# A change to a kernel

A Trainium2 kernel in Tile. Each change is traced through the code before it is run; then its result is given, and at the end why.

## The inputs

From the reference program:

~~~python
D_MODEL = 1024
BATCH = 1
SEQ = 256
DEPTH = 1
N_META = 16
CHUNK = 128
Q_BLOCK = 128
PAD = CHUNK - N_META
D_SSD = 2 * D_MODEL
SSD_HEAD_DIM = 64
H_SSD = D_SSD // SSD_HEAD_DIM
SSD_GROUPS = 4
D_STATE = 128
CONV_K = 4
CONV_DIM = D_SSD + 2 * SSD_GROUPS * D_STATE
H_ATT = 16
ATT_HEAD_DIM = 64
D_ATT = H_ATT * ATT_HEAD_DIM
N_COLS = D_SSD + CONV_DIM + H_SSD + D_ATT + 3 * D_ATT + H_ATT + 2 * D_MODEL
EPS = 1e-6
DEPTH_2 = 2
CONV_CH = 512
N_HEADS = 8
HEAD_DIM = 64
ATTN_CH = N_HEADS * HEAD_DIM
D_MIX = CONV_CH + ATTN_CH
D_IN = 2 * CONV_CH + 3 * ATTN_CH
CONV_K_2 = 31
GRID_W = 64
WIN_R = 8
WIN_C = 16
Q_CB = 16
N_CB = GRID_W // Q_CB
BAND_C = Q_CB + WIN_C
D_FF = 2816
N_EXPERTS = 8
TOP_K = 2
D_FF_EXPERT = 3584
MOE_BLK = 128
N_DENSE = (DEPTH_2 + 1) // 2
N_MOE = DEPTH_2 // 2
D_PLE = 256
LN_EPS = 1e-5
DEEPNORM_ALPHA = (2.0 * DEPTH_2) ** 0.25
DEEPNORM_BETA = (8.0 * DEPTH_2) ** -0.25
_drawn_inputs = setup_inputs
def setup_inputs(seed=0):
    out = dict(first_inputs(seed))
    for name, value in second_inputs(seed + 1).items():
        if name != "x":
            out[name + "_2"] = value
    return out
def setup_inputs(seed=0):
    import zlib
    import numpy as np
    out = dict(_drawn_inputs(seed))
    spreads = {}
    factors = {'b_in_2': 5.729,
     'conv_b_2': 5.953,
     'conv_ln_g_2': 7.331,
     'conv_ln_b_2': 14.11,
     'rpb_2': 64.0,
     'ple_gate_b_2': 25.535,
     'b_out_2': 3.403}
    for name, (base, spread) in spreads.items():
        noise = np.random.default_rng([zlib.crc32(name.encode()), seed]).standard_normal(out[name].shape)
        drawn = base * np.exp(spread * noise) if base else spread * noise
        out[name] = __import__('jax').numpy.asarray(drawn.astype(out[name].dtype))
    for name, factor in factors.items():
        out[name] = (out[name] * factor).astype(out[name].dtype)
    return out
~~~

## The kernel

This version passes the check below. Parts that the changes do not touch are left out, as marked.

~~~python
from contextlib import ExitStack
import numpy as np
import concourse.bass as bass
import concourse.tile as tile
from concourse import mybir
F32 = mybir.dt.float32
F32R = mybir.dt.float32r
BF16 = mybir.dt.bfloat16
I32 = mybir.dt.int32
AF = mybir.ActivationFunctionType
OP = mybir.AluOpType
AX = mybir.AxisListType
PSUM = bass.MemoryType.PSUM
P = 128
D = 1024
NT = 2
KD = 8
META = 16
TALL = META + NT * P
UNIT = 2048
HALVES = 2
RAW3 = 2
SCRATCH = 1024
CKB = 1
NEG = -1e30
EPS = 1e-6
LN_EPS = 1e-5
ALPHA = 4.0 ** 0.25
FF = 2816
KF = FF // P
NE = 8
FE = 3584
NJ = FE // 512
def _kt(w):
    k, n = w.shape
    return w.reshape(k // P, P, n).transpose(1, 0, 2)
def _flat(a):
    return np.ascontiguousarray(a).reshape(P, -1)
def _cols(w):
    return [_flat(_kt(w[:, c:c + 256])) for c in range(0, w.shape[1], 256)]
def _rows(w, width):
    n = UNIT // width
    out = []
    for c in range(0, w.shape[1], width):
        t = _kt(w[:, c:c + width])
        out += [_flat(t[:, k:k + n]) for k in range(0, t.shape[1], n)]
    return out
O_Z, O_XS, O_B, O_C, O_DT, O_ZA, O_Q, O_K, O_V, O_F, O_G = (
# ... lines 49 to 54 left out
    def xbc(g):
        return (_cols(np.concatenate([w_in[:, O_B + P * g:O_B + P * (g + 1)],
                                      w_in[:, O_C + P * g:O_C + P * (g + 1)]], 1))
                + _cols(w_in[:, O_XS + 512 * g:O_XS + 512 * (g + 1)]))
# ... lines 59 to 70 left out
def _stream_mix(w, wo, pw, pg):
    u = _rows(pw, D)
    for c in range(0, 512, 256):
        u += _cols(w[:, c:c + 256]) + _cols(w[:, 512 + c:768 + c])
    for c in range(0, 512, 256):
        u += _cols(w[:, 1024 + c:1280 + c]) + _cols(w[:, 1536 + c:1792 + c])
    u += _rows(w[:, 2048:], 512)
    o = _rows(wo, 512)
    u += [o[1], o[3], o[0], o[2]]
    u += _rows(pg, 512)
    return u
def _stream_ffn(w1, w3, w2):
    u = []
    for c in range(0, FF, 256):
        u += _cols(w1[:, c:c + 256]) + _cols(w3[:, c:c + 256])
    t = np.concatenate([_kt(w2[:, :512]), _kt(w2[:, 512:])], 1)
    return u + [_flat(t[:, k:k + 4]) for k in range(0, 2 * KF, 4)]
def _stream_moe(w1, w3, w2):
    out = np.empty((NE, 6 * NJ, P, UNIT), np.float32)
    for e in range(NE):
        for j in range(NJ):
            c = slice(512 * j, 512 * j + 512)
            out[e, 6 * j:6 * j + 6] = (_rows(w1[e][:, c], 512) + _rows(w3[e][:, c], 512)
                                       + _rows(w2[e][c], 512))
    return out
def _consts():
    i = np.arange(P)
    ident = np.eye(P)
    tri = (i[:, None] <= i[None, :]) * 1.0
    stri = (i[:, None] < i[None, :]) * 1.0
    caus = np.where(i[None, :] > i[:, None], NEG, 0.0)
    sgn = np.where(i < 32, 1.0, -1.0)[:, None]
    iota = np.tile(i[None, :], (P, 1))
    e = np.arange(8)
    less = np.tile(((e[None, :] < e[:, None]) * 1.0).reshape(1, 64), (P, 1))
    return np.concatenate([ident, tri, stri, caus, sgn, iota, less], 1).astype(np.float32)
_, C_TRI, C_STRI, C_CAUS, C_SGN, C_IOTA, C_LESS = 0, 128, 256, 384, 512, 513, 641
N_CONST = 705
def _rpb_index():
    t = np.arange(256)
    r, c = t // 64, t % 64
    dr = r[None, :] - r[:, None] + 7
    dc = np.clip(c[None, :] - c[:, None] + 15, 0, 30)
    lo = np.clip(c - 8, 0, 48)[:, None]
    outside = (c[None, :] < lo) | (c[None, :] >= lo + 16)
    return dr, np.where(outside, 31, dc)
def _per_part(v):
    return np.ascontiguousarray(v.reshape(-1, P).T)
# ... lines 119 to 128 left out
    bdf = np.zeros((P, 1), np.float32)
    bdf[:32, 0] = g["dt_bias"][0]
    bdf[32:48, 0] = g["fgate_bias"][0]
    a["cols1"] = np.concatenate(
        [bdf, _per_part(g["conv_b"][0])] + [_per_part(cw[t]) for t in range(4)]
        + [_per_part(g["gate_bias"][0])], 1)
    a["rows1"] = np.concatenate([g["norm_pre"][0], g["ssd_norm"][0], g["norm_post"][0],
                                 g["a_log"][0], g["d_skip"][0]])[None]
    a["ws2"], a["cols2"], a["rows2"], a["rpb"], a["pT"] = [], [], [], [], []
    dr, dc = _rpb_index()
    for l in range(2):
        a["ws2"] += _stream_mix(g["w_in_2"][l], g["w_out_2"][l], g["ple_w_2"][l], g["ple_gate_w_2"][l])
        if l == 0:
            a["ws2"] += _stream_ffn(g["ffn_w1_2"][0], g["ffn_w3_2"][0], g["ffn_w2_2"][0])
        a["cols2"].append(np.concatenate(
            [_per_part(g["b_in_2"][l])] + [_per_part(g["conv_w_2"][l][t]) for t in range(31)]
            + [_per_part(g[n][l]) for n in ("conv_b_2", "conv_ln_g_2", "conv_ln_b_2")], 1))
        a["rows2"].append(np.stack([g[n][l] for n in ("b_out_2", "ln1_g_2", "ln1_b_2", "ple_gate_b_2",
                                                     "ln2_g_2", "ln2_b_2")]))
        t = np.pad(g["rpb_2"][l], ((0, 0), (0, 0), (0, 1)), constant_values=NEG)[:, dr, dc].reshape(4, 2, NT, P, NT * P)
        a["rpb"].append(t.transpose(0, 3, 1, 2, 4).reshape(4, P, 1024))
        a["pT"].append(_kt(np.ascontiguousarray(g["p_2"][l, 0].T)))
    a["ws2"], a["cols2"], a["rows2"], a["rpb"], a["pT"] = (
        np.stack(a[n]) for n in ("ws2", "cols2", "rows2", "rpb", "pT"))
    a["rows_in"] = np.stack([g["ln_in_g_2"], g["ln_in_b_2"]])
    a["wm"] = _stream_moe(g["moe_w1_2"][0], g["moe_w3_2"][0], g["moe_w2_2"][0])
    a["wr"] = np.concatenate([_flat(_kt(g["w_router_2"][0])), _per_part(g["ln2_g_2"][1]), _per_part(g["ln2_b_2"][1])], 1)
    return a
R_PRE, R_SSD, R_POST, R_AL = 0, 1024, 3072, 4096
def _steps(order):
    return [(e, order[:i].count(e)) for i, e in enumerate(order)]
def _moe_order(steps):
    out = []
    for i in range(len(steps) + 1):
        if i < len(steps):
            out += [(steps[i][0], 6 * steps[i][1] + t) for t in ((0, 2, 1, 3) if steps[i][0] in TURNS else range(4))]
        if i:
            out += [(steps[i - 1][0], 6 * steps[i - 1][1] + t) for t in (4, 5)]
    return out
TURNS = (0, 1, 4, 5, 6, 7)
STEPS = _steps((0, 0, 0) + (4, 2, 0) * 4 + (4, 2) * 3 + (1, 5, 6) * NJ + (7, 3) * NJ)
EARLY = 12
WIDE = (1, 2, 3)
MORE = 5
SUMS = {2: "b", 4: "a", 5: "b", 6: "a", 7: "c", NE: "c"}
WHOLE = [a + i for a in (0, 52) for i in (1, 2, 3, 4, 15, 16)]
FIXED = [e for e, _ in _moe_order(STEPS)].index(4)
class Unit:
    def __init__(self, raw, parts, width):
        self.raw = raw.rearrange("p (k c) -> p k c", c=width)
        self.parts = [[t.rearrange("p (k c) -> p k c", c=width) for t in p] for p in parts]
        self.n = UNIT // width
    def __call__(self, k, c=slice(None)):
        i, k = divmod(k, self.n // len(self.parts))
        return [t[:, k, c] for t in self.parts[i]]
class Kern:
    def __init__(self, tc, ctx, A, nring=(4, 3)):
        self.tc, self.nc, self.A, self.ctx = tc, tc.nc, A, ctx
        nc = self.nc
        self.dram = ctx.enter_context(tc.tile_pool(name="dram", bufs=1, space=bass.MemoryType.DRAM))
        self.const = ctx.enter_context(tc.tile_pool(name="const", bufs=1))
        self.rawp = ctx.enter_context(tc.tile_pool(name="rawp", bufs=nring[0]))
        self.splp = ctx.enter_context(tc.tile_pool(name="splp", bufs=HALVES * nring[1]))
        self.small = ctx.enter_context(tc.tile_pool(name="small", bufs=2))
        self.ps = ctx.enter_context(tc.tile_pool(name="ps", bufs=1, space=PSUM))
        self.hold = ctx.enter_context(ExitStack())
        self.x1 = self.hold.enter_context(tc.tile_pool(name="hold", bufs=1, side="right")).tile([P, NT, D], F32, name="ha")
        self.raws, self.spls = [self.rawp] * nring[0], [self.splp] * (HALVES * nring[1])
        self.ahead, self.ready = 2, []
        self.srcs = [(A["ws"][i],) for i in range(A["ws"].shape[0])]
        self.srcs += [(A["ws2"][i], i not in WHOLE) for i in range(A["ws2"].shape[0])]
        if "wm" in A:
            self.srcs += [(A["wm"][0, u], e in WIDE) for e, u in _moe_order(STEPS)[:FIXED]]
    def load_ident(self):
        self.cst = self.const.tile([P, N_CONST], F32, name="cst")
        self.nc.scalar.dma_start(self.cst[:, :P], self.A["consts"][:, :P])
        self.ident = self.cst[:, :P]
    def load_consts(self):
        nc, c = self.nc, self.cst
        nc.sync.dma_start(c[:, P:], self.A["consts"][:, P:])
        self.tri = c[:, C_TRI:C_TRI + P]
        self.stri = c[:, C_STRI:C_STRI + P]
        self.sgn = c[:, C_SGN:C_SGN + 1]
        self.ones = self.const.tile([P, P], F32, name="ones")
        nc.gpsimd.memset(self.ones, 1.0)
        self.identb = self.const.tile([P, P], BF16, name="identb")
        nc.vector.tensor_copy(self.identb, self.ident)
        self.nidentb = self.const.tile([P, P], BF16, name="nidentb")
        nc.vector.tensor_scalar(self.nidentb, self.ident, -1.0, None, op0=OP.mult)
        self.causb = self.const.tile([P, P], BF16, name="causb")
# ... lines 219 to 221 left out
    def bank(self, shape, name):
        return self.ps.tile(shape, F32, name=name, bufs=2 if name == "tp" else 3)
    def prepare(self, src, split=True):
        nc = self.nc
        raw = self.next_of(self.raws).tile([P, UNIT], F32, name="raw")
        nc.sync.dma_start(raw, src)
        out, w = [], UNIT // HALVES
        for i in range(HALVES if split else 0):
            splp = self.next_of(self.spls)
            hi = splp.tile([P, w], F32R, name="whi")
            lo = splp.tile([P, w], F32R, name="wlo")
# ... lines 233 to 237 left out
    def next_of(self, pools):
        pools.append(pools.pop(0))
        return pools[-1]
    def rows_unit(self, width):
        while self.srcs and len(self.ready) <= self.ahead:
            self.ready.append(self.prepare(*self.srcs.pop(0)))
        return Unit(*self.ready.pop(0), width)
    def cols_unit(self):
        return self.rows_unit(256)
    def mm3(self, out, lhi, llo, rhi, rlo, start, stop):
        nc = self.nc
        nc.tensor.matmul(out, lhi, rhi, start=start, stop=False)
        nc.tensor.matmul(out, lhi, rlo, start=False, stop=False)
        nc.tensor.matmul(out, llo, rhi, start=False, stop=stop)
    def f_out(self, out, w, c, x, t0, t1):
        n = w.n
        for k in range(n):
            if w.parts:
                self.mm3(out, *w(k, slice(c, c + P)),
                         x[0][:, k, t0:t1], x[1][:, k, t0:t1], k == 0, k == n - 1)
            else:
                self.nc.tensor.matmul(out, w.raw[:, k, c:c + P], x[2][:, k, t0:t1], start=k == 0, stop=k == n - 1)
    def t_out(self, outs, w, k0, x, t0, kall):
        n = w.n
        for tb in range(NT):
            for k in range(n):
                kk = k0 + k
                s = slice(t0 + tb * P, t0 + (tb + 1) * P)
                self.mm3(outs[tb], x[0][:, kk, s], x[1][:, kk, s], *w(k),
                         kk == 0, kk == kall - 1)
    def t_jobs(self, jobs, x, t0=0):
        for tb in range(NT):
            s = slice(t0 + tb * P, t0 + (tb + 1) * P)
            for outs, w, ks in jobs:
                for k, kk, start, stop in ks:
                    if w.parts:
                        self.mm3(outs[tb], x[0][:, kk, s], x[1][:, kk, s], *w(k), start, stop)
                    else:
                        self.nc.tensor.matmul(outs[tb], x[2][:, kk, s], w.raw[:, k], start=start, stop=stop)
    def split(self, hi, lo, src):
        self.nc.scalar.copy(hi, src)
        self.nc.vector.tensor_sub(lo, src, hi.bitcast(F32))
    def rstd(self, v, n=P):
        nc = self.nc
        y, t, p = (self.small.tile([P, 2], F32, name="rs_" + c)[:n, :v.shape[1]] for c in "ytp")
        nc.vector.tensor_scalar(y.bitcast(I32), v.bitcast(I32), -0.5, 1597463007.0,
                                op0=OP.mult, op1=OP.add)
        def vyy():
            if v.shape[1] == 1:
                nc.vector.scalar_tensor_tensor(t, y, v, y, op0=OP.mult, op1=OP.mult)
            else:
                nc.vector.tensor_mul(t, y, v)
                nc.vector.tensor_mul(t, t, y)
# ... lines 291 to 298 left out
    def row(self, pool, src, off, n, name, bufs=None, eng=None):
        t = pool.tile([P, n], F32, name=name, bufs=bufs)
        ap = bass.AP(tensor=src.tensor, offset=src.offset + off, ap=[[0, P], [1, n]])
        (eng or self.nc.scalar).dma_start(t, ap)
        return t
    def all_rows(self, src, r0, n, c0, width):
        w = src.shape[1]
        return bass.AP(tensor=src.tensor, offset=src.offset + r0 * w + c0, ap=[[0, P], [w, n], [1, width]])
    def rms_scale(self, x, n, width, scr, eps):
        nc = self.nc
        ss = self.small.tile([P, 1], F32, name="ss")[:n]
        nc.scalar.activation(scr, x, AF.Square, accum_out=ss)
        v = self.small.tile([P, 1], F32, name="ssv")[:n]
        nc.vector.tensor_scalar(v, ss, 1.0 / width, eps, op0=OP.mult, op1=OP.add)
        return self.rstd(v, n)
    def first_block(self):
        tc, nc, A = self.tc, self.nc, self.A
        with ExitStack() as ctx:
            ph = ctx.enter_context(tc.tile_pool(name="b1", bufs=1))
            u = (ph.tile([P, KD, TALL], F32R, name="uhi"), ph.tile([P, KD, TALL], F32R, name="ulo"))
            self.cols1 = ph.tile([P, 137], F32, name="cols1")
            with tc.tile_pool(name="dts", bufs=1, side="right") as rp:
                wdf = rp.tile([P, KD * 48], F32, name="wdf")
                al = rp.tile([P, 64], F32, name="al")
# ... lines 323 to 326 left out
            with tc.tile_pool(name="ssd", bufs=1, side="right") as sp:
                af = self.x1.rearrange("p a b -> p (a b)").rearrange("p (k t) -> p k t", t=NT * P)
                with tc.tile_pool(name="att", bufs=1) as ap:
# ... lines 330 to 334 left out
                yp = ctx.enter_context(tc.tile_pool(name="yT", bufs=1))
                y = (yp.tile([P, 16, NT * P], F32R, name="yhi"), yp.tile([P, 16, NT * P], F32R, name="ylo"))
                p1 = yp.tile([P, KD, NT * P], F32, name="p1")
                self.hgb = yp.tile([P, 16], F32, name="hgb")
# ... lines 339 to 346 left out
            self.rowp = self.hold.enter_context(tc.tile_pool(name="rows", bufs=1, side="right"))
            self.hctx = self.ctx.enter_context(ExitStack())
            self.hp = self.hctx.enter_context(tc.tile_pool(name="hT", bufs=1, side="right"))
            self.ple_load(0)
            with tc.tile_pool(name="mrg", bufs=1, side="right") as mp:
                return self.b1_merge(mp, yp, u, y, af, p1)
    def b1_gate(self, j, half, u, dst):
        w = self.cols_unit()
        for e in range(2):
            m = 8 * half + 2 * j + e
            acc = self.bank([P, NT * P], "acc")
            self.f_out(acc, w, e * P, u, META, TALL)
            self.nc.scalar.activation(dst[e], acc, AF.Tanh, scale=0.5, bias=self.hgb[:, m:m + 1])
    def b1_norm(self, u, others):
        tc, nc, A = self.tc, self.nc, self.A
        with tc.tile_pool(name="nrm", bufs=1, side="right") as pool:
            xs = []
            self.load_ident()
            xm = pool.tile([META, D], F32, name="xm")
            for tb in range(NT):
                x = pool.tile([P, D], F32, name=f"x{tb}")
# ... lines 368 to 375 left out
            for x, n, c0 in xs:
                xn = pool.tile([P, D], F32, name="xn", bufs=3)[:n]
# ... lines 378 to 386 left out
    def b1_dt(self, sc, rp, u, raw, al):
        tc, nc, A = self.tc, self.nc, self.A
        N = 48
        dsk = sc.tile([P, 32], F32, name="dsk")
        nc.vector.tensor_scalar(dsk, al[:, 32:], 0.5, None, op0=OP.mult)
        abc = rp.tile([P, 32], F32, name="abc")
        nc.scalar.activation(abc, al[:, 0:32], AF.Exp)
        nc.vector.tensor_scalar(abc, abc, -1.0, None, op0=OP.mult)
        with tc.tile_pool(name="dt", bufs=1, side="right") as pool:
            hi = pool.tile([P, KD, N], F32R, name="wdfh")
            lo = pool.tile([P, KD, N], F32R, name="wdfl")
# ... lines 398 to 401 left out
            sb = pool.tile([N, 1], F32, name="sb")
            nc.vector.tensor_mul(sb, self.cols1[:N, 0:1], self.sgn[:N])
            t = {n: pool.tile([N, TALL], F32, name="dt_" + n) for n in ("x", "e", "z", "q", "p")}
# ... lines 405 to 419 left out
            spt = rp.tile([P, 3, N], F32, name="spt")
# ... lines 421 to 425 left out
        adt = rp.tile([P, 3, 32], F32, name="adt")
# ... lines 427 to 443 left out
        acs = rp.tile([P, 3, 32], F32, name="acs")
        tot = rp.tile([P, 2, 32], F32, name="tot")
        nck = rp.tile([P, 3, 16], F32, name="nck")
# ... lines 447 to 451 left out
        dd = sc.tile([P, 2, 32], F32, name="dd")
# ... lines 453 to 458 left out
        cdec = sc.tile([P, 32], F32, name="cdec")
        nc.scalar.activation(cdec, tot[:, 1], AF.Exp)
        ea = sc.tile([P, 2, 32], F32, name="ea")
        nc.scalar.activation(ea, acs[:, 1:], AF.Exp)
        nc.vector.tensor_scalar(ea, ea, 0.5, None, op0=OP.mult)
        dth = sc.tile([P, 2, 32], F32, name="dth")
        nc.vector.tensor_scalar(dth, spt[:, 1:, :32], 0.125, None, op0=OP.mult)
        nacs = sc.tile([P, 2, 32], F32, name="nacs")
        nc.vector.tensor_scalar(nacs, acs[:, 1:], -1.0, None, op0=OP.mult)
        self.s = dict(nacs=nacs, dd=dd, cdec=cdec, ea=ea, dth=dth, dsk=dsk)
        nckn = rp.tile([P, 3, 16], F32, name="nckn")
        nc.vector.tensor_scalar(nckn[:M, 0], nck[:M, 0], -1.0, None, op0=OP.mult)
        nc.vector.tensor_scalar(nckn[:, 1:], nck[:, 1:], -1.0, None, op0=OP.mult)
        self.future = sc.tile([P, P], F32, name="future")
        nc.vector.tensor_scalar(self.future, tri, -NEG, NEG, op0=OP.mult, op1=OP.add)
        self.racs = self.dram.tile([32, NT * P], F32, name="racs")
        self.rnck = self.dram.tile([16, TALL], F32, name="rnck")
        for src, dst, n, ck in ((nckn, self.rnck, 16, cks),
# ... lines 477 to 480 left out
            t = rp.tile([32, TALL], F32, name="rows", bufs=2)[:n, :ck[-1][1]]
            nc.vector.tensor_copy(t, tp[:n, :ck[-1][1]])
            nc.scalar.dma_start(dst, t)
    def conv_tile(self, sp, ps, m, out):
        nc, c = self.nc, self.cols1
        w = [c[:, 25 + 24 * t + m:26 + 24 * t + m] for t in range(4)]
        acc = sp.tile([P, TALL], F32, name="cacc", bufs=2)
        nc.scalar.activation(acc, ps, AF.Identity, bias=c[:, 1 + m:2 + m], scale=w[3])
        for d in (1, 2, 3):
            nc.vector.scalar_tensor_tensor(acc[:, d:], ps[:, :TALL - d], w[3 - d], acc[:, d:],
                                           op0=OP.mult, op1=OP.add)
        th = sp.tile([P, TALL], F32, name="cth", bufs=1)
        nc.scalar.activation(th, acc, AF.Tanh, scale=0.5)
        nc.vector.scalar_tensor_tensor(out, th, 1.0, acc, op0=OP.add, op1=OP.mult)
    def b1_xbc(self, sp, g, u):
        nc = self.nc
        cks = ((0, META), (META, META + P), (META + P, TALL))
        bc = sp.tile([P, 2, TALL], F32, name="bc", bufs=2)
# ... lines 499 to 503 left out
        bt = sp.tile([P, 2, P], F32, name="bt", bufs=2)
# ... lines 505 to 510 left out
        for j in range(4):
# ... lines 512 to 515 left out
            x = sp.tile([P, TALL], F32, name="xf", bufs=4)
            self.conv_tile(sp, acc, 4 * g + j, x)
            xf.append(x)
        xt = sp.tile([P, 3, 512], F32, name="xt", bufs=2)
# ... lines 520 to 526 left out
    def b1_z(self, sp, g, u):
        nc = self.nc
        zw = sp.tile([P, NT, 512], F32, name="zw", bufs=2)
        zp = [self.bank([P, 512], "acc") for _ in range(NT)]
        for k0 in (0, 4):
            w = self.rows_unit(512)
            self.t_out(zp, w, k0, u, META, KD)
        for tb in range(NT):
            nc.scalar.activation(zw[:, tb], zp[tb], AF.Tanh, scale=0.5)
            nc.vector.scalar_tensor_tensor(zw[:, tb], zw[:, tb], 1.0, zp[tb], op0=OP.add, op1=OP.mult)
        return zw
    def b1_ssd(self, sp, g, parts, zw, y):
# ... lines 539 to 543 left out
        def hb(t, n=P):
            return t[:n, hs][:, :, None].to_broadcast([n, 8, 64])
        def v8(t):
            return t.rearrange("p (h d) -> p h d", d=64)
        xw = sp.tile([P, 512], F32, name="xw", bufs=1)
        h = [sp.tile([P, 512], F32, name=f"h{c}") for c in range(2)]
# ... lines 550 to 553 left out
        xw = sp.tile([P, 512], F32, name="xw", bufs=1)
# ... lines 555 to 559 left out
        for c in (1, 2):
# ... lines 561 to 563 left out
            seg = sp.tile([P, 8, P], F32, name="seg", bufs=3)
# ... lines 565 to 569 left out
            xd = sp.tile([P, 512], F32, name="xd", bufs=2)
# ... lines 571 to 577 left out
            yt = sp.tile([P, 512], F32, name="yt", bufs=2)
            t1 = sp.tile([P, 512], F32, name="xw", bufs=1)
            t2 = sp.tile([P, 512], F32, name="xw", bufs=1)
# ... lines 581 to 592 left out
    def b1_qkv(self, ap, g, u):
        nc = self.nc
        cks = ((0, META), (META, META + P), (META + P, TALL))
        q = ap.tile([P, 2, 2, NT * P], F32, name="q", bufs=2)
        nc.gpsimd.memset(q[64:, :, 0], 0.0)
        nc.gpsimd.memset(q[:64, :, 1], 0.0)
        k = ap.tile([P, 2, TALL], F32, name="k", bufs=2)
        v = ap.tile([P, 2, TALL], F32, name="v", bufs=1)
        vt = ap.tile([P, 3, 256], F32, name="vt", bufs=2)
        z = ap.tile([P, 2, NT * P], F32, name="z", bufs=2)
# ... lines 603 to 626 left out
    def b1_att(self, ap, g, q, k, vt, z, a):
        nc = self.nc
        heads = [self.b1_logits(ap, g, hd, q, k) for hd in range(2)]
        for m in range(2):
# ... lines 631 to 634 left out
            pm = ap.tile([META, 2, NT, P], F32, name="pm", bufs=2)
            pts = []
            for e in range(2):
# ... lines 638 to 643 left out
                pts.append(ap.tile([P, 3, P], F32, name="pt", bufs=4))
# ... lines 645 to 659 left out
    def b1_logits(self, ap, g, hd, q, k):
        nc = self.nc
        m, e = divmod(hd, 2)
        if hd == 0:
            self.ck = ap.tile([P, 4, TALL], F32, name="ck", bufs=CKB)
# ... lines 665 to 667 left out
        for tb in range(NT):
# ... lines 669 to 672 left out
            L = ap.tile([P, TALL], F32, name="L", bufs=6)[:, :n]
            mx = self.small.tile([P, 1], F32, name="mx", bufs=4)
            nc.vector.tensor_tensor_reduce(out=L, in0=sp, in1=ck[:, :n], scale=1.0, scalar=3e38,
                                           op0=OP.add, op1=OP.min, accum_out=mx)
            sm = self.small.tile([P, 1], F32, name="smx", bufs=4)
# ... lines 678 to 682 left out
    def b1_merge(self, mp, yp, u, y, af, p1):
        tc, nc, A = self.tc, self.nc, self.A
        T = NT * P
        a = self.transposed()
        self.split(a[0], a[1], af)
        mhi = mp.tile([P, KD, T], F32R, name="mhi")
        mlo = mp.tile([P, KD, T], F32R, name="mlo")
# ... lines 690 to 694 left out
        gas = yp.tile([P, 4, T], F32, name="yhi")
# ... lines 696 to 708 left out
        outs = [[self.ps.tile([P, 512], F32, name="sm" if c * tb else "acc", bufs=3) for tb in range(NT)]
                for c in range(2)]
        gp = self.row(yp, A["rows1"], R_POST, D, "ylo", eng=nc.sync)
        xr = yp.tile([P, NT, D], F32, name="p1")
        for tb in range(NT):
            nc.sync.dma_start(xr[:, tb], A["x"][tb])
        ss = mp.tile([P, NT, 2], F32, name="ss2")
        scr = mp.tile([P, 512], BF16, name="scr")
# ... lines 717 to 726 left out
        with tc.high_priority():
            for tb in range(NT):
                v = self.small.tile([P, 1], F32, name="ssv")
# ... lines 730 to 739 left out
    def layer_norm(self, x, out, g, b, n=D, eps=LN_EPS):
        nc = self.nc
        k = n // 512
        st = self.small.tile([P, 2, 6], F32, name="lnst")
        for j in range(k):
            nc.vector.bn_stats(st[:, j], x[:, 512 * j:512 * j + 512])
        mv = self.small.tile([P, 2], F32, name="lnmv")
        nc.vector.bn_aggr(mv, st[:, :k].rearrange("p a b -> p (a b)"))
        v = self.small.tile([P, 1], F32, name="lnv")
# ... lines 749 to 757 left out
    def to_f(self, h, tb, hT):
        for q in range(2):
            tp = self.bank([P, 4, P], "tp")
            for k in range(4):
                self.nc.tensor.transpose(tp[:, k], h[:, (4 * q + k) * P:(4 * q + k + 1) * P], self.ident)
            hi, lo, whole = (t[:, 4 * q:4 * q + 4, tb * P:tb * P + P] for t in hT)
            self.nc.scalar.copy(whole, tp)
            self.split(hi, lo, tp)
    def rowk(self, src, off, name="row"):
        return self.row(self.rowp, src, off, D, "row", bufs=2)
    def second_block(self, hT, out):
        tc, nc = self.tc, self.nc
        keep = self.ctx.enter_context(tc.tile_pool(name="keep2", bufs=1))
        h, other = self.x1, keep.tile([P, NT, D], F32, name="hb")
        wr = keep.tile([P, KD * (NE + 2)], F32, name="wr")
        nc.scalar.dma_start(wr, self.A["wr"])
        self.gb = wr[:, KD * NE:]
        self.wr = tuple(keep.tile([P, KD, NE], F32R, name=n) for n in ("wrh", "wrl"))
# ... lines 776 to 785 left out
    def ple_load(self, l):
        T = NT * P
        pT = self.hp.tile([P, 2, T], F32, name="pT")
        self.nc.scalar.dma_start(pT, self.A["pT"][l])
        self.p = self.hp.tile([P, 2, T], F32R, name="phi"), self.hp.tile([P, 2, T], F32R, name="plo")
        self.split(*self.p, pT)
    def ple_prod(self, l):
        phi, plo = self.p
        self.pw = self.hp.tile([P, NT, D], F32, name="pw")
# ... lines 795 to 808 left out
    def transposed(self):
        return tuple(self.hp.tile([P, KD, NT * P], F32 if n == "hh" else F32R, name=n) for n in ("hhi", "hlo", "hh"))
    def mix(self, l, h, hT, h1):
        tc, nc, A = self.tc, self.nc, self.A
        T = NT * P
        self.ple_prod(l)
        with ExitStack() as ctx:
            mp = ctx.enter_context(tc.tile_pool(name="mix", bufs=1, side="right"))
            cl = mp.tile([P, 156], F32, name="cols2")
            nc.scalar.dma_start(cl, A["cols2"][l])
            rows = [self.rowk(A["rows2"], (6 * l + j) * D) for j in range(3)]
            hb = mp.tile([P, 8], F32, name="hb")
            nc.vector.tensor_scalar(hb[:, :4], cl[:, 4:8], 0.5, None, op0=OP.mult)
            nc.vector.tensor_scalar(hb[:, 4:], cl[:, 8:12], 0.125, None, op0=OP.mult)
            u = mp.tile([P, 4, T + 30], F32, name="u")
            nc.gpsimd.memset(u[:, :, :15], 0.0)
            nc.gpsimd.memset(u[:, :, T + 15:], 0.0)
            cv = mp.tile([P, 4, T], F32, name="cv")
            for j in range(2):
                wa = self.cols_unit()
                wg = self.cols_unit()
                for e in range(2):
# ... lines 831 to 833 left out
                    a = mp.tile([P, T], F32, name="a", bufs=2)
# ... lines 835 to 837 left out
                    t = mp.tile([P, T], F32, name="gt", bufs=2)
                    nc.scalar.activation(t, pg, AF.Tanh, scale=0.5, bias=hb[:, m:m + 1])
                    nc.vector.scalar_tensor_tensor(u[:, m, 15:15 + T], t, 1.0, a, op0=OP.add, op1=OP.mult)
            q = mp.tile([P, 4, 2, T], F32, name="q")
            nc.gpsimd.memset(q[64:, :, 0], 0.0)
            nc.gpsimd.memset(q[:64, :, 1], 0.0)
            k = mp.tile([P, 4, T], F32, name="k")
            Ls = []
            def logits(hd):
                Ls.append(self.nb_logits(mp, hd, q, k, A["rpb"][l]))
# ... lines 848 to 864 left out
            v = mp.tile([P, NT, 512], F32, name="v")
# ... lines 866 to 871 left out
            cat = (mp.tile([P, KD, T], F32R, name="cathi"), mp.tile([P, KD, T], F32R, name="catlo"))
# ... lines 873 to 889 left out
            cn = mp.tile([P, NT, 512], F32, name="q")
# ... lines 891 to 895 left out
            for m in range(4):
# ... lines 897 to 899 left out
                s = mp.tile([P, T], F32, name="cs", bufs=2)
                t = mp.tile([P, T], F32, name="ct", bufs=2)
# ... lines 902 to 907 left out
            outs = [[self.ps.tile([P, 512], F32, name="sm" if c * tb else "acc", bufs=3) for tb in range(NT)]
# ... lines 909 to 921 left out
    def nb_logits(self, mp, hd, q, k, rpb):
        nc = self.nc
        T = NT * P
        m, e = divmod(hd, 2)
        if e == 0:
            self.rb = mp.tile([P, 2, NT, T], F32, name="rb", bufs=2)
            nc.scalar.dma_start(self.rb.rearrange("p a b c -> p (a b c)"), rpb[m])
        out = []
        for tb in range(NT):
            sp = self.bank([P, T], "acc")
            nc.tensor.matmul(sp, q[:, m, e, tb * P:tb * P + P], k[:, m], start=True, stop=True)
            L = mp.tile([P, T], F32, name="L", bufs=6)
            mx = self.small.tile([P, 1], F32, name="mx", bufs=4)
# ... lines 935 to 937 left out
            sm = self.small.tile([P, 1], F32, name="smx", bufs=4)
# ... lines 939 to 943 left out
    def nb_out(self, mp, hd, L, v, cl, cat):
        nc = self.nc
        T = NT * P
# ... lines 947 to 956 left out
        self.pts.append(mp.tile([P, 2, T], F32, name="pt", bufs=3))
# ... lines 958 to 981 left out
    def dense(self, l, h, hT, h2):
        tc, nc, A = self.tc, self.nc, self.A
        T = NT * P
        with ExitStack() as ctx:
            fp = ctx.enter_context(tc.tile_pool(name="ffn", bufs=1, side="right"))
            r = h
            pb = self.rowk(A["rows2"], (6 * l + 3) * D)
            self.ple(h, hT, r, [pb[:, :512], pb[:, 512:]], fp.tile([P, NT, 512], F32, name="ghi"))
            g2 = self.rowk(A["rows2"], (6 * l + 4) * D)
            b2 = self.rowk(A["rows2"], (6 * l + 5) * D)
            ghi = fp.tile([P, KF, T], F32R, name="ghi")
            glo = fp.tile([P, KF, T], F32R, name="glo")
            for j in range(FF // 256):
                w1 = self.cols_unit()
                w3 = self.cols_unit()
                for e in range(2):
# ... lines 998 to 1000 left out
                    s = fp.tile([P, T], F32, name="s", bufs=3)
# ... lines 1002 to 1006 left out
            outs = [[self.ps.tile([P, 512], F32, name="sm" if c * tb else "acc", bufs=3) for tb in range(NT)]
# ... lines 1008 to 1025 left out
    def moe(self, l, h, hT, out):
        tc, nc, A = self.tc, self.nc, self.A
        mm = nc.tensor.matmul
        with ExitStack() as ctx:
            raw2 = ctx.enter_context(tc.tile_pool(name="raw2", bufs=4))
            mp = ctx.enter_context(tc.tile_pool(name="moe", bufs=1))
            self.gat = ctx.enter_context(tc.tile_pool(name="gat", bufs=1))
            self.xgs, self.xns, self.ohs = [], [self.gat], [self.gat] * 2
            rctx = ctx.enter_context(ExitStack())
            raw3 = rctx.enter_context(tc.tile_pool(name="raw3", bufs=RAW3))
            self.raws = [raw2] * 4 + [raw3] * RAW3 + self.raws
            rctx2 = ctx.enter_context(ExitStack())
            rt = rctx2.enter_context(tc.tile_pool(name="rt", bufs=1))
            wrh, wrl = self.wr
            thi = mp.tile([P, NT, D], F32R, name="thi")
            tlo = mp.tile([P, NT, D], F32R, name="tlo")
            with tc.high_priority():
# ... lines 1043 to 1047 left out
                lt = rt.tile([NE, NT * P], F32, name="lt")
# ... lines 1049 to 1052 left out
                lg = rt.tile([P, NT, NE], F32, name="lg")
                nc.vector.tensor_copy(lg, lq)
                sel = rt.tile([P, NT, NE], F32, name="sel")
                for tb in range(NT):
                    gt = rt.tile([P, NE, NE], F32, name="gt", bufs=2)
                    eq = rt.tile([P, NE, NE], F32, name="eq", bufs=2)
# ... lines 1059 to 1072 left out
                pos = rt.tile([P, NT, NE], F32, name="pos")
                nc.vector.scalar_tensor_tensor(pos, pp[:, :2], 1.0, sel, op0=OP.add, op1=OP.mult)
                nc.vector.tensor_scalar(pos, pos, -1.0, None, op0=OP.add)
                mx = rt.tile([P, NT], F32, name="rmx")
                gs = rt.tile([P, NT], F32, name="rsum")
                gate = rt.tile([P, NT, NE], F32, name="gate")
# ... lines 1079 to 1085 left out
                cnt = rt.tile([P, NE], F32, name="cnt")
# ... lines 1087 to 1090 left out
            gt = rt.tile([P, NE, NE], F32, name="gt", bufs=2)
            eq = rt.tile([P, NE, NE], F32, name="eq", bufs=2)
            key = rt.tile([P, NE], F32, name="key")
# ... lines 1094 to 1097 left out
            rank = rt.tile([P, NE], F32, name="rank")
            nc.vector.tensor_reduce(rank, gt, axis=AX.X, op=OP.add)
            perm = rt.tile([P, NE, NE], F32, name="perm")
            nc.vector.tensor_tensor(perm, rank[:, None, :].to_broadcast([P, NE, NE]),
                                    iota[:, :, None].to_broadcast([P, NE, NE]), op=OP.is_equal)
            def choose(dst, src, ind, n):
                nc.vector.tensor_mul(eq[:, :n], ind, src[:, None, :].to_broadcast([P, n, NE]))
                nc.vector.tensor_reduce(dst, eq[:, :n], axis=AX.X, op=OP.add)
            whof = rt.tile([P, NE + 1 + MORE], F32, name="whof")
            choose(whof[:, :NE], iota, perm, NE)
            caps = rt.tile([P, NE + 1], F32, name="caps")
# ... lines 1109 to 1113 left out
            ovf = rt.tile([P, NE + 1], F32, name="ovf")
# ... lines 1115 to 1118 left out
            order = rt.tile([P, NE + 1], F32, name="order")
            choose(order[:, :NE], ovf[:, :NE], self.less, NE)
            nc.vector.tensor_reduce(order[:, NE:], ovf[:, :NE], axis=AX.X, op=OP.add)
            ind = rt.tile([P, MORE, NE + 1], F32, name="ind")
            for i in range(MORE):
                nc.vector.scalar_tensor_tensor(ind[:, i], order, float(i), ovf, op0=OP.is_equal, op1=OP.mult)
            def overflowing(dst, src):
                some = rt.tile([P, NE + 1], F32, name="some", bufs=2)
                nc.vector.tensor_copy(some[:, :NE], src)
                nc.vector.tensor_copy(some[:, NE:], src[:, 0:1])
                if dst[1] is not None:
                    nc.vector.tensor_sub(some, some, dst[1])
                each = rt.tile([P, MORE, NE + 1], F32, name="each", bufs=2)
                nc.vector.tensor_mul(each, ind, some[:, None, :].to_broadcast([P, MORE, NE + 1]))
                nc.vector.tensor_reduce(dst[0], each, axis=AX.X, op=OP.add)
            overflowing((whof[:, NE:NE + MORE], None), whof[:, :NE])
            who = mp.tile([P, NE + 1 + MORE], I32, name="who")
            nc.vector.tensor_copy(who, whof)
            posp = mp.tile([P, NT, NE + 1 + MORE], F32, name="posp")
            gatep = mp.tile([P, NT, NE + 1 + MORE], F32, name="gatep")
# ... lines 1139 to 1152 left out
            raw4 = ctx.enter_context(tc.tile_pool(name="raw4", bufs=1, side="right"))
            self.raws = [raw4] + self.raws
            self.ahead = 3
            self.mp = ctx.enter_context(tc.tile_pool(name="exp", bufs=1, side="right"))
            self.xgs, self.xns, self.ohs = [], [self.gat], [self.gat] * 2
            def narrow():
                self.raws = [p for p in self.raws if p is not raw3]
            def widen():
                rctx.close()
                more = ctx.enter_context(tc.tile_pool(name="more", bufs=1, side="right"))
                self.xgs = [more] * 4
                self.xns = [more] * 3 + self.xns
                self.ohs = [more] * 4 + self.ohs
                self.ya = more
            es = [nc.sync.value_load(who[0:1, i:i + 1], min_val=0, max_val=NE - 1) for i in range(1, NE)]
            self.srcs += [(A["wm"][0, u] if e == 0 else self.wsrc(es[e - 1], u), e in WIDE)
                          for e, u in _moe_order(STEPS)[FIXED:]]
            a, b, q = P, P // 2, P // 4
            fin, stats, gb = [], [], []
            def rows():
                for i in range(2):
                    t = self.ya.tile([P, D], F32, name="y" + "ab"[i])
                    for c in range(2):
                        acc = self.bank([P, 4, P], "acc")
                        for k in range(4):
                            at = KD * i + 4 * c + k
                            mm(acc[:, k], self.gb[:, at:at + 1].to_broadcast([P, P]), self.ident, start=True, stop=True)
                        nc.scalar.copy(t[:, 512 * c:512 * c + 512], acc.rearrange("p a b -> p (a b)"))
                    gb.append(t)
                fin.extend(self.turn_of(self.xgs, [P, D], "xg", F32) for _ in range(2))
                stats.append(self.mp.tile([P, NT, 2, 6], F32, name="stats"))
            def done(sums):
                self.last_norm(r, sums, fin, stats[0], *gb, out)
            self.passes(posp, gatep, STEPS, r, first, [
                {4: [(4, b)]}, {2: [(2, a)]}, {1: [(1, a), (NE, b)], 5: [(5, b)]},
                {6: [(6, q)], 7: [(7, q)]}, {3: [(3, a)]}], (NE, 2, 4, 5, 6, 7), {2: narrow, 3: widen, len(STEPS) - NJ: rows}, done)
            n = nc.values_load(who[0:1, NE + MORE:], min_val=0, max_val=MORE)
            with ExitStack() as some:
                for i in range(MORE):
                    some.enter_context(tc.If(n > i))
                    e = nc.sync.value_load(who[0:1, NE + i:NE + i + 1], min_val=0, max_val=NE - 1)
                    steps = _steps((2,) * NJ)
                    self.srcs, self.ready = [(self.wsrc(e, u),) for _, u in _moe_order(steps)], []
                    self.passes(posp, gatep, steps, r, {}, [{2: [(NE + 1 + i, a)]}], done=done)
    def last_norm(self, x, sums, out, st, g, b, dst):
        nc = self.nc
# ... lines 1199 to 1204 left out
        mv = self.small.tile([P, NT, 2], F32, name="mv2", bufs=1)
        for tb in range(NT):
            nc.vector.bn_aggr(mv[:, tb], st[:, tb].rearrange("p a b -> p (a b)"))
        v = self.small.tile([P, NT], F32, name="lnv2", bufs=1)
        nc.vector.tensor_scalar(v, mv[:, :, 1], LN_EPS, None, op0=OP.add)
        r = self.rstd(v)
        for tb in range(NT):
            mu, rr = mv[:, tb, 0:1], r[:, tb:tb + 1]
            if tb == 0:
                o = out[tb][:, 768:]
                m = self.small.tile([P, 1], F32, name="lnm")
# ... lines 1216 to 1228 left out
    def wsrc(self, e, u):
        return self.A["wm"][bass.ds(e, 1), u].rearrange("a p c -> (a p) c")
    def one_hot(self, pos, group):
        oh = self.gat.tile([P, NT, 2 * P], F32R, name="oh")
        at = 0
        for e, n in sum(group.values(), []):
            for tb in range(NT):
                self.nc.vector.tensor_scalar(oh[:, tb, at:at + n], self.iota[:, :n], pos[:, tb, e:e + 1], None,
                                             op0=OP.is_equal)
            at += n
        return oh
    def gather(self, gate, group, oh):
        nc = self.nc
        mm = nc.tensor.matmul
        blocks = sum(group.values(), [])
        starts = [sum(n for _, n in blocks[:i]) for i in range(len(blocks) + 1)]
        width = starts[-1]
        gsl = self.gat.tile([P, 3], F32, name="gsl", bufs=5)
        xs = [tuple(self.turn_of(self.xgs, [P, KD, P], "xg") for _ in range(2)) if n == P else
              (self.turn_of(self.xns, [P, KD, n], "xn", F32),) for _, n in blocks]
        for k in range(0, KD, 2):
            for i, src in enumerate(self.t):
                acc = self.bank([P, 2, 2 * P], "acc")
                for q in range(2):
                    for tb in range(NT):
                        mm(acc[:, q, :width], src[:, tb, (k + q) * P:(k + q + 1) * P], oh[:, tb, :width],
                           start=tb == 0, stop=tb == 1)
                for (_, n), at, x in zip(blocks, starts, xs):
                    src, dst = acc[:, :, at:at + n], x[i if n == P else 0][:, k:k + 2]
                    if n == P or i == 0:
                        nc.scalar.copy(dst, src)
                    else:
                        nc.vector.tensor_add(dst, dst, src)
        gp = self.bank([P, 3], "sm")
        out = []
        for i, ((e, n), at, x) in enumerate(zip(blocks, starts, xs)):
            tp = self.bank([P, NT, P], "tp")
            for tb in range(NT):
                o = oh[:, tb, at:at + n].bitcast(F32)
                for a in range(0, P, n):
                    mm(tp[a:a + n, tb], o, self.ident, start=True, stop=True)
                    mm(gp[a:a + n, i:i + 1], o, gate[:, tb, e:e + 1], start=tb == 0, stop=tb == 1)
            ohT = self.turn_of(self.ohs, [P, NT, P], "ohT")
            nc.scalar.copy(ohT, tp)
            out.append((e, x, ohT, gsl[:, i:i + 1]))
        nc.vector.tensor_copy(gsl[:, :len(blocks)], gp[:, :len(blocks)])
        return {e: [out.pop(0) for _ in b] for e, b in group.items()}
    def turn_of(self, pools, shape, name, dtype=F32R):
        pool = self.next_of(pools)
        return pool.tile(shape, dtype, name=name, bufs=pools.count(pool))
    def passes(self, pos, gate, steps, r, got, groups, aside=(), events={}, done=None):
        todo, left, ys = None, None, {}
        groups = list(groups)
        for i, step in enumerate(steps + [None]):
            new = None
            if i in events:
                events[i]()
            if len(steps) > NJ and i == EARLY:
                got.update(self.gather(gate, groups[0], self.one_hot(pos, groups.pop(0))))
            for e, _ in steps[i:i + (3 if i > 2 else 1)]:
                if e not in got:
                    got.update(self.gather(gate, groups[0], self.one_hot(pos, groups.pop(0))))
            later = None
            if step:
                e, j = step
                out, later = self.hidden([b[1] for b in got[e]], e in TURNS)
                new = (e, j, out)
            if left:
                self.scatter(left, r)
                left = None
            if not step:
                break
            if todo:
                e, j, gs = todo
                if j == 0:
                    ys[e] = [self.ya.tile([P, D], F32, name="y" + SUMS[b[0]]) if b[0] in aside else
                             [self.bank([P, 512], "sm") for _ in range(2)] for b in got[e]]
                    ys[e] = [[y[:, :512], y[:, 512:]] if b[0] in aside else y for y, b in zip(ys[e], got[e])]
                here = [b[0] in aside for b in got[e]]
                self.down(ys[e], gs, j, here, (0,))
                later()
                self.down(ys[e], gs, j, here, (1,))
                if j == NJ - 1:
                    left = self.scaled(ys[e], got[e])
            else:
                later()
            todo = new
        done(self.last_sums(r, todo, ys, got, aside))
    def last_sums(self, r, todo, ys, got, aside):
        nc = self.nc
        e, j, gs = todo
        here = [b[0] in aside for b in got[e]]
        cc = [slice(512 * i, 512 * i + 512) for i in range(2)]
        def scatter(c, parts):
            for tb in range(NT):
                for i, (_, ohT, t) in enumerate(parts):
                    nc.tensor.matmul(outs[tb], ohT[:, tb], t, start=c == 0 and i == 0, stop=i == len(parts) - 1)
                if c == 0:
                    nc.vector.tensor_add(r[:, tb, cc[0]], r[:, tb, cc[0]], outs[tb])
        self.down(ys[e], gs, j, here, (0,))
# ... lines 1329 to 1339 left out
    def hidden(self, xs, turns):
# ... lines 1341 to 1352 left out
        for h in hs:
            t = mp.tile([P, 512], F32, name="eg", bufs=3)
            nc.scalar.activation(t, h[0], AF.Copy if len(h) == 1 else AF.Silu)
            h[0] = t
        out = []
        def later():
            for x, h in zip(xs, hs):
                if len(h) == 2:
                    nc.vector.tensor_mul(h[0], *h)
                tp = self.bank([P, 4, P], "tp")
# ... lines 1363 to 1366 left out
                if len(h) == 2:
                    gh, gl = (mp.tile([P, 4, P], F32R, name="egs", bufs=4) for _ in range(2))
# ... lines 1369 to 1373 left out
    def products(self, xs):
        hs = [[self.bank([P, 512], "acc") for _ in x] for x in xs]
        for k0 in (0, 4):
            ws = [self.rows_unit(512) for _ in range(2)]
            for x, h in list(zip(xs, hs))[::-1 if k0 == 0 else 1]:
                if len(x) == 2:
                    for w, acc in zip(ws, h):
                        for k in range(4):
# ... lines 1382 to 1392 left out
    def gated(self, tp, n):
        nc = self.nc
        g = self.mp.tile([P, 4, n], F32, name="g4", bufs=4)
        if n == 64:
            s = self.mp.tile([P, 4, n], F32, name="g2", bufs=2)
            nc.scalar.activation(s, tp[:, :, :n], AF.Silu)
            nc.vector.tensor_mul(g, s, tp[:, :, n:])
        else:
            s = self.mp.tile([P, 8, n], F32, name="g2", bufs=2)
# ... lines 1402 to 1406 left out
    def pair(self, out, x, kx, w, k, first, last, n):
        if len(x) == 2:
            self.mm3(out, x[0][:, kx], x[1][:, kx], *w(k), first and k == 0, last and k == n - 1)
        else:
            s = x[0].shape[-1]
            m = P // s
            h = s * (k % m)
            self.nc.tensor.matmul(out[h:h + s], x[0][:, kx], w.raw[:, k], start=first and k < m,
                                  stop=last and k >= n - m)
    def down(self, ys, gs, j, aside, halves=(0, 1), between={}):
        nc = self.nc
        outs = [[self.ps.tile([P, 512], F32, name=n, bufs=3) for n in ("sm", "acc")] if a else y
                for y, a in zip(ys, aside)]
        for c in halves:
            w = self.rows_unit(512)
            for y, g, a in list(zip(outs, gs, aside))[::-1 if c == 0 else 1]:
                for k in range(4):
                    self.pair(y[c], g, k, w, k, a or j == 0, a or j == NJ - 1, 4)
                    if k in between:
                        between[k]()
# ... lines 1427 to 1433 left out
    def scaled(self, ys, blocks, halves=(0, 1)):
        nc, mp = self.nc, self.mp
        out = []
        for c in halves:
            for y, (_, _, ohT, gate) in zip(ys, blocks):
                yh = mp.tile([P, 512], F32R, name="yh", bufs=2)
                yl = mp.tile([P, 512], F32R, name="yl", bufs=2)
                nc.scalar.activation(yh, y[c], AF.Copy, scale=gate)
                nc.vector.scalar_tensor_tensor(yl, y[c], gate, yh.bitcast(F32), op0=OP.mult, op1=OP.subtract)
                out += [(c, ohT, yh), (c, ohT, yl)]
        return out
    def scatter(self, parts, r):
        nc = self.nc
        for c in range(2):
            some = [p for p in parts if p[0] == c]
            for tb in range(NT):
                acc = self.bank([P, 512], "acc")
                for i, (_, ohT, t) in enumerate(some):
                    nc.tensor.matmul(acc, ohT[:, tb], t, start=i == 0, stop=i == len(some) - 1)
                cc = slice(512 * c, 512 * c + 512)
                nc.vector.tensor_add(r[:, tb, cc], r[:, tb, cc], acc)
def _program(tc, A, out):
    with ExitStack() as ctx:
        k = Kern(tc, ctx, A)
        k.second_block(k.first_block(), out)
def kernel(**inputs):
    import concourse.bacc as bacc
    from concourse.bass_utils import run_bass_kernel_spmd
    arrays = {k: np.ascontiguousarray(v) for k, v in _host(inputs).items()}
    nc = bacc.Bacc("TRN2", target_bir_lowering=False, num_devices=1, dynamic_dma_scratch_size=SCRATCH)
    aps = {k: nc.dram_tensor(f"in_{k}", v.shape, mybir.dt.from_np(v.dtype), kind="ExternalInput").ap()
           for k, v in arrays.items()}
    out = nc.dram_tensor("out_0", (NT, P, D), F32, kind="ExternalOutput").ap()
    with tile.TileContext(nc) as tc:
        _program(tc, aps, out)
    r = run_bass_kernel_spmd(nc, [{f"in_{k}": v for k, v in arrays.items()}], core_ids=[0])
    return np.asarray(r.results[0]["out_0"]).reshape(1, NT * P, D)
~~~

## The check

Each version is built for the chip and then run in the instruction-level simulator with its race detector on. The run must end, and the outputs must be finite and agree with the reference within bounds. A version can fail by a data race, a semaphore race, a deadlock, NaN or inf, wrong values, a read of memory that it has not written, or a refusal by the build. The simulator fills memory that was never written with NaN and refuses most reads of bytes that still belong to an earlier tile. Tile gives a tile its slot at its first write; tiles of one tag take their slots in the order in which the code first writes them, while other ready work may be reordered; a deadlock over slots is found when the kernel is built.

## Change 1, to the kernel above

~~~diff
--- before.py
+++ after.py
@@ -166,8 +166,8 @@
             out += [(steps[i - 1][0], 6 * steps[i - 1][1] + t) for t in (4, 5)]
     return out
 TURNS = (0, 1, 4, 5, 6, 7)
-STEPS = _steps((0, 0, 0) + (4, 2, 0) * 4 + (4, 2) * 3 + (1, 5, 6) * NJ + (7, 3) * NJ)
-EARLY = 12
+STEPS = _steps((0, 0, 0, 4) + (4, 2) * 3 + (0, 2, 4, 2) * 2 + (0, 4, 0) + (1, 5, 6) * NJ + (7, 3) * NJ)
+EARLY = (13, 18)
 WIDE = (1, 2, 3)
 MORE = 5
 SUMS = {2: "b", 4: "a", 5: "b", 6: "a", 7: "c", NE: "c"}
@@ -1283,9 +1283,9 @@
             new = None
             if i in events:
                 events[i]()
-            if len(steps) > NJ and i == EARLY:
+            if len(steps) > NJ and i in EARLY:
                 got.update(self.gather(gate, groups[0], self.one_hot(pos, groups.pop(0))))
-            for e, _ in steps[i:i + (3 if i > 2 else 1)]:
+            for e, _ in steps[i:i + (1 if i < 3 else 2 if i == 3 else 3)]:
                 if e not in got:
                     got.update(self.gather(gate, groups[0], self.one_hot(pos, groups.pop(0))))
             later = None
~~~

### Trace

1. Hunk by hunk.
- `STEPS`: the first 21 entries are reordered. This sets the weight order through `_moe_order`, `FIXED`, and the `events` keys.
- `EARLY`: 12 becomes `(13, 18)`.
- `passes`: `i in EARLY` gathers twice. The look-ahead is 1 step for i<3, 2 at i=3, then 3. `gather` touches tags `xg`, `xn`, `ohT`, `gsl`, `oh` and PSUM tags `acc`, `sm`, `tp`.

2. Are the step counts still right? The new order is 0,0,0,4 (i=0..3); 4,2,4,2,4,2 (4..9); 0,2,4,2 (10..13); 0,2,4,2 (14..17); 0,4,0 (18..20). Expert 0 occurs 3+2+2 = 7 times, expert 4 occurs 1+3+2+1 = 7, and expert 2 occurs 3+4 = 7, which is NJ. The length stays 21+21+14 = 56, so `rows` still fires at 49.

3. `FIXED` is the index of the first 4: 4 units at i=0, then 4+2 at i=1 and 4+2 at i=2, giving 16 as before. All streamed units before it belong to rank 0. Weight consumption derives from the same `STEPS`, so loads and uses agree.

4. Which group is gathered when? At i=3, `steps[3:5]` is 4,4 and takes `{4}`, after `widen`. At i=4, `steps[4:7]` is 4,2,4 and takes `{2}`. At i=13 comes `{1, NE, 5}`; at i=18 comes `{6, 7}`, formerly i=21. The group `{3}` comes at i=41, where `steps[41:44]` first reaches a 3. Every rank is gathered before its first step.

5. PSUM `sm` has 3 slots. Rank 0 is not in `aside`, so it holds two from i=1 until `scaled` at i=21; the third serves `down` and the gathers' `gp`. `ys[1]` first appears at i=22, after that `scaled`. SBUF sums: `ya` passes from 4 (done at i=20) to 6 (i=24), and `yb` from 2 (done at i=18) to 5 (i=23). No conflict appears there.

6. `xg`: four slots in `more`. Rank 2 takes two and rank 1 takes two at i=13; rank 3 at i=41 reuses the pair of 2, last read at step 17. This fits.

7. `xn`: after `widen`, `self.xns = [more] * 3 + self.xns`, so three turns go to `more` (bufs=3) and the fourth to `gat` (bufs=1). Turns run: 4 to `more`, NE to `more`, 5 to `more`, 6 to `gat`, 7 to `more`. So 7 needs a fourth `more` slot. Is one free at i=18? NE and 5 have not yet been used. The `xn` of 4 is still read by `self.hidden([b[1] for b in got[e]], ...)` at i=19, since step 19 is a 4. None is free. In the old order the gather stood at i=21, after the last 4 at step 19.

8. Could the scheduler just run step 19 first? In the gather, each `acc` bank is emptied by copies or adds into the `xn` tiles of both 6 and 7. The loop over k makes four trips, at least one `acc` tile each, eight if `self.t` is the pair `thi`, `tlo`; `acc` has 3 slots. The first `acc` tile cannot be released until 7's `xn` has a slot, so the gather's later `acc` tiles never get their first write. Tiles of one tag are first written in code order, so every later `acc` tile waits. `products` draws `self.bank([P, 512], "acc")`, so step 19's matmuls would stand behind the gather.

9. The turned path inside `hidden` is left out and might use `tp` instead. Does that escape? `ohT` turns are `[more] * 4 + [gat] * 2`: 4, 2, 1, NE in `more`, 5 and 6 in `gat`, 7 back in `more`. The `ohT` of 7 needs a slot held by 4, 2, 1 or NE, each read by a `scatter` written after the gather (2's, the earliest, at i=19), which writes `acc` and so stands behind the gather. Its `tp` bank cannot drain. If the unseen first gather put rank 0 in `gat`, as `[self.gat] * 2` suggests, 6's `ohT` waits on rank 0's scatter at i=22 and holds the other `tp` bank. Both routes then close on themselves.

10. Rank 0's own `xn` points the same way: with `self.xgs` empty before `widen`, its block can only use `xns`, which is `gat` with one slot. Rank 0 is read at steps 18 and 20, while 6's `xn` wants that slot at i=18. The gathering call itself is among the left-out lines, but step 7 does not depend on it.

11. Forecast: the shift of the `{6, 7}` gather to i=18 should form a slot cycle. Its `xn` for 7 waits on rank 4's step 19, which waits on PSUM banks the gather holds. Tile frees a slot only after all readers, so stale data or a race is not expected; the build should find the cycle. Steps 2 to 6 hold no earlier failure.

Verdict before the run: it deadlocks (chance of passing: 4 in 100).

### Result

The version deadlocked.

~~~text
DeadlockException: Deadlock detected!
Tile oh_14439 (needed by I-14440, InstTensorScalarPtr from kernel.py::1236) is waiting for a slot of tag 'oh' (without tag= or offset=, a tile's tag is its name) of pool 'gat' (bufs=1); all of that tag's slots are held by oh_12036.
Tile xn_12042 (needed by I-12049, InstTensorCopy from kernel.py::1259) is waiting for a slot of tag 'xn' (without tag= or offset=, a tile's tag is its name) of pool 'gat' (bufs=1); all of that tag's slots are held by xn_10077.
Tile acc_12065 (needed by I-12066, InstMatmult from kernel.py::1254) is waiting for a slot of tag 'acc' (without tag= or offset=, a tile's tag is its name) of pool 'ps' (bufs=3); all of that tag's slots are held by acc_12044, acc_12051, acc_12058.
Tile ohT_12118 (needed by I-12119, InstTensorCopy from kernel.py::1272) is waiting for a slot of tag 'ohT' (without tag= or offset=, a tile's tag is its name) of pool 'gat' (bufs=2); all of that tag's slots are held by ohT_10136, ohT_11531.
Tile ohT_12137 (needed by I-12138, InstTensorCopy from kernel.py::1272) is waiting for a slot of tag 'ohT' (without tag= or offset=, a tile's tag is its name) of pool 'more' (bufs=4); all of that tag's slots are held by ohT_10415, ohT_10526, ohT_11509, ohT_11520.
Tile raw_12235 (needed by I-12236, InstDMACopy from kernel.py::227) is waiting for a slot of tag 'raw' (without tag= or offset=, a tile's tag is its name) of pool 'rawp' (bufs=4); all of that tag's slots are held by raw_11992, raw_12010, raw_12185, raw_12211.
Tile raw_12277 (needed by I-12278, InstDMACopy from kernel.py::227) is waiting for a slot of tag 'raw' (without tag= or offset=, a tile's tag is its name) of pool 'raw2' (bufs=4); all of that tag's slots are held by raw_12029, raw_12141, raw_12247, raw_12249.
Tile raw_12299 (needed by I-12300, InstDMACopy from kernel.py::227) is waiting for a slot of tag 'raw' (without tag= or offset=, a tile's tag is its name) of pool 'raw4' (bufs=1); all of that tag's slots are held by raw_12171.
[cut]
~~~

## Trying a fix

Steps 7, 8 and 10 found it. `xn_12042`, rank 6's in `gat`, waits for `xn_10077`, likely rank 0's; `acc_12065` waits behind the gather's three banks. The message is cut before any line for rank 7. The 18 in `EARLY` is the fault; the gather needs steps 19 and 20 first.

~~~diff
--- before.py
+++ after.py
@@ -168,5 +168,5 @@
 TURNS = (0, 1, 4, 5, 6, 7)
 STEPS = _steps((0, 0, 0, 4) + (4, 2) * 3 + (0, 2, 4, 2) * 2 + (0, 4, 0) + (1, 5, 6) * NJ + (7, 3) * NJ)
-EARLY = (13, 18)
+EARLY = (13,)
 WIDE = (1, 2, 3)
 MORE = 5
~~~

The look-ahead now gathers `{6, 7}` at i=21, after `hidden` of steps 19 and 20, so both `xn` slots can free and `acc` drains. The new risk is rank 6's `ohT`: it waits for rank 0's scatter at i=22 and holds one `tp` bank. Rank 7's `ohT` gets its slot from the scatter of 2 at i=19, so the other `tp` bank should carry `later`. That needs left-out lines to manage with one bank, which seems likely. Chance of passing: 85 in 100.

The patched version passed the check.

The run confirms that the reordered `STEPS` build and pass once look-ahead gathers `{6, 7}` at i=21; it was not run on a chip. The patch cures the slot cycle and gives up the part of the change that gathered this group at i=18, before steps 18 to 20. The pass shows no deadlock over `tp` but not how `later` shares its banks: the forecast guessed there at left-out lines. The reading of the message before the patch was wrong in one point: by turn, `ohT_12137` in `more` is rank 7's, so the printed part does hold a line for rank 7; only the wait of its `xn` is not printed.

## Why change 1 failed

The rule that decides the case comes from the stated slot discipline: a slot is freed only after its last reader, and tiles of one tag are first written in code order. Before the change, rank 0's last step was 14 and look-ahead gathered `{6, 7}` at i=21, after the last `hidden` of ranks 0 and 4, so both old `xn` tiles had been read in code before the gather's `acc` banks were drawn.

On a chip. The build stops while the instructions are being ordered, so no program exists and nothing reaches a chip.

The trace in hindsight. The forecast of a deadlock was right. Steps 7, 8 and 10 decided it: no `xn` slot at i=18, and undrained `acc` banks ahead of the steps that would free one.

The trace led with 7's `xn` in `more`; the message prints the one in `gat`, which step 10 reached. The wait of 7's `xn` follows from the code but is not in the printed part. Step 9 left open where rank 0's `ohT` sits; the full `gat` slots of that tag fit its guess. The wait of a fourth `acc` tile behind three held ones bears out the argument of step 8, but its sentence that the gather's later `acc` tiles never get their first write is too wide: the second and third got banks, and only those from the fourth on wait. Step 10, and step 9 for rank 6's `ohT`, leaned on an unprinted first `gather` call; step 8 took it that step 19 draws `acc` through `products`, which rests on the left-out part of `hidden`. Step 7 needed neither.

The patched version passed with the new step order kept, so the order alone was not the fault.

To carry over. When a gather is moved earlier, or a reader of an older tile later, list by turn the pool of each new `xn` and `ohT` and the old tiles that hold its slots there, and check that the last reader of one of them (one for each new tile) is written before the gather. If it is not, check whether that reader needs PSUM banks which the gather keeps undrained.
